# A change to a kernel

A Trainium2 kernel in Tile for eight cores. Each change is traced through the code before it is run; then its result is given, and at the end why.

## The inputs

From the reference program:

~~~python
D_MODEL = 2048
BATCH = 1
SEQ = 256
DEPTH = 1
HEAD_DIM = 128
N_HEADS_FOX = 8
N_HEADS_DIL = 8
D_FOX = N_HEADS_FOX * HEAD_DIM
D_DIL = N_HEADS_DIL * HEAD_DIM
MIX_WIDTH = D_FOX + D_DIL
D_IN_PROJ = 3 * D_FOX + N_HEADS_FOX + 3 * D_DIL
D_FF = 256 * (-(-8 * D_MODEL // (3 * 256)))
PLE_DIM = 256
Q_BLOCK = 128
DILATED_PATTERNS = ((128, 1), (512, 4), (2048, 16))
N_REL_BUCKETS = 32
REL_MAX_DISTANCE = 2048
RMS_EPS = 1e-6
NEG_INF = -1e30
kernel_name = "hybrid_fox_dilated_macaron_block"
_drawn_inputs = setup_float32
def setup_float32(seed: int = 0) -> dict:
    key = jax.random.key(0)
    ks = jax.random.split(key, 24)
    nrm = lambda k, shape, s: jax.random.normal(k, shape, jnp.float32) * s
    gain = lambda k: 1.0 + 0.05 * jax.random.normal(k, (DEPTH, D_MODEL), jnp.float32)
    return {
        "x": nrm(ks[0], (BATCH, SEQ, D_MODEL), 1.0),
        "p": nrm(ks[1], (DEPTH, BATCH, SEQ, PLE_DIM), 1.0),
        "norm_ffn1": gain(ks[2]),
        "ffn1_w_gate": nrm(ks[3], (DEPTH, D_MODEL, D_FF), D_MODEL ** -0.5),
        "ffn1_w_up": nrm(ks[4], (DEPTH, D_MODEL, D_FF), D_MODEL ** -0.5),
        "ffn1_w_down": nrm(ks[5], (DEPTH, D_FF, D_MODEL), D_FF ** -0.5),
        "norm_mix": gain(ks[6]),
        "w_in": nrm(ks[7], (DEPTH, D_MODEL, D_IN_PROJ), D_MODEL ** -0.5),
        "b_f": 2.0 + nrm(ks[8], (DEPTH, N_HEADS_FOX), 0.1),
        "w_o": nrm(ks[9], (DEPTH, MIX_WIDTH, D_MODEL), MIX_WIDTH ** -0.5),
        "norm_ffn2": gain(ks[10]),
        "ffn2_w_gate": nrm(ks[11], (DEPTH, D_MODEL, D_FF), D_MODEL ** -0.5),
        "ffn2_w_up": nrm(ks[12], (DEPTH, D_MODEL, D_FF), D_MODEL ** -0.5),
        "ffn2_w_down": nrm(ks[13], (DEPTH, D_FF, D_MODEL), D_FF ** -0.5),
        "norm_ple": gain(ks[14]),
        "w_ple_gate": nrm(ks[15], (DEPTH, D_MODEL, D_MODEL), D_MODEL ** -0.5),
        "w_ple_proj": nrm(ks[16], (DEPTH, PLE_DIM, D_MODEL), PLE_DIM ** -0.5),
        "rel_table": nrm(ks[17], (N_REL_BUCKETS, N_HEADS_DIL), 0.5),
        "norm_final": 1.0 + 0.05 * jax.random.normal(ks[18], (D_MODEL,), jnp.float32),
    }
def setup_float32(seed=0):
    import zlib
    import numpy as np
    out = dict(_drawn_inputs(seed))
    spreads = {}
    factors = {'norm_ffn1': 2.674,
     'b_f': 24.752,
     'norm_ffn2': 3.314,
     'norm_ple': 52.91,
     'norm_mix': 6.443}
    for name, (base, spread) in spreads.items():
        noise = np.random.default_rng([zlib.crc32(name.encode()), seed]).standard_normal(out[name].shape)
        drawn = base * np.exp(spread * noise) if base else spread * noise
        out[name] = __import__('jax').numpy.asarray(drawn.astype(out[name].dtype))
    for name, factor in factors.items():
        out[name] = (out[name] * factor).astype(out[name].dtype)
    return out
def setup_inputs():
    return {k: jnp.asarray(v).astype(jnp.bfloat16) for k, v in setup_float32(0).items()}
~~~

## The kernel

This version passes the check below. Parts that the changes do not touch are left out, as marked.

~~~python
import math
import numpy as np
import concourse.bass as bass
from concourse import mybir
from concourse.libnrt import PhysicalAddress, get_dma_mask_from_physical, logical_to_physical_core_id
BF = mybir.dt.bfloat16
F32 = mybir.dt.float32
FH = mybir.dt.float16
HS = 1.0 / 16
ALU = mybir.AluOpType
ACTF = mybir.ActivationFunctionType
PE = mybir.EngineType.PE
POOL = mybir.EngineType.Pool
D, S, FF = 2048, 256, 704
# ... lines 15 to 18 left out
def input_shard_spec():
    col = (None, None, CORES)
    row = (None, CORES, None)
    return {
        "ffn1_w_gate": col, "ffn1_w_up": col, "ffn1_w_down": row,
        "ffn2_w_gate": col, "ffn2_w_up": col, "ffn2_w_down": row,
        "w_ple_gate": col, "w_ple_proj": col,
        "norm_mix": (None, CORES), "norm_ffn2": (None, CORES), "norm_ple": (None, CORES),
        "norm_final": (CORES,), "w_o": row,
    }
def _peers(arm):
    me = arm.logical % 8
    base = arm.logical - me
    ps = int(arm) % 128
    out = []
    for r in range(8):
        pd = logical_to_physical_core_id(base + r, arm.node_id_4, trn_type="TRN2")
        assert pd // 8 == ps // 8
        mask = sum(1 << e for e in ENGINES[(ps ^ pd) % 8])
        assert mask & ~get_dma_mask_from_physical(ps, pd) == 0
        out.append((r, PhysicalAddress.from_phys(pd), mask))
    return me, out
def _bucket(d):
    me, nb, mx = 16, 32, 2048
    dd = np.maximum(d, 1).astype(np.float32)
    large = me + (np.log(dd / np.float32(me)) / np.float32(math.log(mx / me)) * np.float32(nb - me)).astype(np.int32)
    large = np.minimum(large, nb - 1)
    return np.where(d < me, d, large)
def kernel(tc, ins, outs):
    nc = tc.nc
    pe, act, dve, pool_e, sp = nc.tensor, nc.scalar, nc.vector, nc.gpsimd, nc.sync
    out = outs[0]
    pid = sp.partition_id()
    u = np.arange(383) - 127
    dist = 128 - u
    oh = np.zeros((2, 32, 384), np.float32)
    for m in range(383):
        if dist[m] >= 0:
            oh[1, _bucket(np.array([dist[m]]))[0], m] = 1.0
    p_i, j_i = np.arange(128)[:, None], np.arange(256)[None, :]
    dd = 128 + p_i - j_i
    cnt = ((dd >= 0) & (dd <= 128)).astype(int) + ((dd >= 0) & (dd % 4 == 0)) + ((dd >= 0) & (dd % 16 == 0))
    lnc = np.where(cnt > 0, np.log(np.maximum(cnt, 1)), -1e30)
    causal = np.where(dd >= 0, 0.0, -1e30)
    k_i, q_i = np.arange(128)[:, None], np.arange(128)[None, :]
    tri = np.concatenate([-(k_i <= q_i).astype(np.float32), -np.ones((128, 128))], axis=1)
    import ml_dtypes
    base_d = nc.inline_tensor(np.stack([causal, lnc]).astype(np.float32), name="cbase")
    tri_d = nc.inline_tensor(np.stack([tri, 0 * tri]).astype(np.float16), name="ctri")
    oh_d = nc.inline_tensor(oh.astype(ml_dtypes.bfloat16), name="conehot")
    id_d = nc.inline_tensor(np.eye(128).astype(ml_dtypes.bfloat16), name="cident")
    from contextlib import ExitStack
# ... lines 71 to 77 stand in the diff
        DR = ctx.enter_context(tc.tile_pool(name="dr", bufs=1, space=bass.MemoryType.DRAM))
        def mm(shape=(128, 512), dt=F32):
            return MM.tile(list(shape), dt, name="mmt", tag="mm")
        def aux(shape=(128, 512), dt=F32):
            return AUX.tile(list(shape), dt, name="auxt", tag="aux")
        kind = pid // 4
        Sync = mybir.DependencyInfo(mybir.DependencyClass.Sync, mybir.DependencyReason.SCHED_ONLY)
        window = []
        def load(o, i, paced=0):
            d = sp.dma_start(out=o, in_=i)
# ... lines 88 to 93 stand in the diff
        xt = [xt2[:, h, :] for h in range(2)]
        load(xt[0], ins["x"][0, 0:128, :])
        g1r = P.tile([16, 128], BF, name="g1r")
        act.dma_start(out=g1r[:], in_=ins["norm_ffn1"][0, :].rearrange("(k p) -> k p", p=128))
        xT2 = P.tile([128, 2, 16, 128], BF, name="xT2", tag="xT")
        xT = [xT2[:, h, :, :] for h in range(2)]
        def gu_tile(n, c):
            wg, wu = ins[f"ffn{n}_w_gate"], ins[f"ffn{n}_w_up"]
            t = WGU.tile([128, 2, 2 * FF], BF, name="wgut", tag="wgu")
            if n == 1 and c == 0:
                for k in range(2):
                    rows = slice(k * 128, (k + 1) * 128)
                    load(t[:, k, 0:FF], wg[0, rows, :])
                    load(t[:, k, FF:2 * FF], wu[0, rows, :])
                return t
            rows = slice(c * 256, (c + 1) * 256)
            load(t[:, :, 0:FF], wg[0, rows, :].rearrange("(k p) f -> p k f", p=128), 2 * (n == 2))
            load(t[:, :, FF:2 * FF], wu[0, rows, :].rearrange("(k p) f -> p k f", p=128), 2 * (n == 2))
            return t
        def down_tiles(n):
# ... lines 114 to 120 stand in the diff
            return dn
        gu1 = [gu_tile(1, 0)]
        load(xt[1], ins["x"][0, 128:256, :])
        gu1 += [gu_tile(1, c) for c in range(1, 8)]
        tcol = P.tile([32, 2], BF, name="tcol")
        bft = P.tile([128, 2], BF, name="bft")
        ohs = P.tile([32, 384], BF, name="ohs")
        hsel = (pid % 4) * 2
        with nc.allow_non_contiguous_dma(reason="two columns"):
            load(tcol[:], ins["rel_table"][:, bass.ds(hsel, 2)])
            load(bft[:], ins["b_f"][0:1, bass.ds(hsel, 2)].to_broadcast([128, 2]))
        load(ohs[:], oh_d[bass.ds(kind, 1), :, :].rearrange("o p f -> (o p) f"))
        base = P.tile([128, 256], F32, name="base")
        load(base[:], base_d[bass.ds(kind, 1), :, :].rearrange("o p f -> (o p) f"))
        tris = P.tile([128, 256], FH, name="tris")
        load(tris[:], tri_d[bass.ds(kind, 1), :, :].rearrange("o p f -> (o p) f"))
        dn1 = down_tiles(1)
        xo = [P.tile([128, 256], BF, name=f"xo{h}") for h in range(2)]
        for h in range(2):
            load(xo[h][:], ins["x"][0, h * 128:(h + 1) * 128, bass.ds(pid * 256, 256)])
        gs = P.tile([128, 3, 2], BF, name="gs")
        for i, nme in enumerate(("norm_mix", "norm_ffn2", "norm_ple")):
            load(gs[:, i, :], ins[nme][0, :].rearrange("(k p) -> p k", p=128))
        win = [P.tile([128, 8, 776], BF, name=f"win{i}") for i in range(2)]
        shift = pid * 256 + kind * 2056
        for i in range(2):
# ... lines 147 to 153 stand in the diff
        idh = P.tile([128, 128], FH, name="idh")
        dve.tensor_copy(idh[:], idb[:])
        id2 = P.tile([128, 128], BF, name="id2")
        dve.tensor_scalar(id2[:], idb[:], 2.0 * HS, None, ALU.mult)
        zeros = P.tile([128, 512], BF, name="zeros")
        dve.memset(zeros[:], 0.0)
# ... lines 160 to 179 stand in the diff
                 for i, t in enumerate(agr_f)]
# ... lines 181 to 208 stand in the diff
                dve.tensor_copy(t[:], ps[:])
                rho[h] = t
            rho, inv, rho_later = {}, {}, {}
            def turn_x(h):
                for q in range(4):
                    ps = mm([128, 512], BF) if h == 0 else aux([128, 512], BF)
                    for k in range(4):
                        kt = q * 4 + k
                        pe.transpose(ps[:, k * 128:(k + 1) * 128], xt2[:, h, kt * 128:(kt + 1) * 128], idb[:])
                    dst, src = xT[h][:, q * 4:q * 4 + 4, :], ps[:].rearrange("p (k t) -> p k t", k=4)
                    if q == 1 and h == 0:
                        dve.tensor_copy(dst, src)
                    else:
                        act.copy(dst, src)
            def warm(n):
                ps = aux()
                for _ in range(n):
                    pe.matmul(ps[:], zeros[:, 0:128], zeros[:], start=True, stop=True)
            def stats_x(h):
                sq = W2.tile([128, D], BF, name="sqx", tag="snd")
# ... lines 229 to 237 stand in the diff
            def gu_alloc():
                return [mm(), mm(), mm()]
            cuts = [(0, 512), (512, 1024), (1024, 1408)]
            def gu_step(bk, src, gu, kt):
                for b, (lo, hi) in zip(bk, cuts):
                    w = gu[kt // 2][:, kt % 2, lo:hi]
                    pe.matmul(b[:, 0:hi - lo], src(kt), w.bitcast(FH) if gu is gu1 else w, start=kt == 0, stop=kt == 15)
            def ffn_act(bk, r):
                s = W2.tile([128, FF], F32, name="silu", tag="silu")
                hh = W2.tile([128, FF], FH, name="hh", tag="hh")
                act.activation(s[:, 0:512], bk[0][:, 0:512], ACTF.Silu, scale=r[:])
                act.activation(s[:, 512:704], bk[1][:, 0:192], ACTF.Silu, scale=r[:])
                rh = W2.tile([128, 1], F32, name="rhs", tag="rhs")
                dve.tensor_scalar(rh[:], r[:], HS, None, ALU.mult)
# ... lines 252 to 260 stand in the diff
                dve.tensor_copy(hT[:, 0:3, :], ps[:, 0:3, :])
# ... lines 262 to 313 stand in the diff
                return src
            def rstd_gathered(s, h):
                ss = P.tile([128, 1], F32, name=f"ss{s}{h}")
                dve.tensor_reduce(ss[:], agr[s, h][:, :, 128],
# ... lines 318 to 327 stand in the diff
            pe.transpose(psg[:], g1r[:], idb[0:16, 0:16])
            g1f = P.tile([128, 16], F32, name="g1f")
            dve.tensor_copy(g1f[:], psg[:])
            turn_x(0)
            bkA, bkB = gu_alloc(), gu_alloc()
            stepA = lambda kt: gu_step(bkA, lambda k: xT[0][:, k, :], gu1, kt)
            stepB = lambda kt: gu_step(bkB, lambda k: xT[1][:, k, :], gu1, kt)
            for kt in range(2):
                scaled(kt)
                stepA(kt)
            turn_x(1)
            for kt in range(2):
                stepB(kt)
            for kt in range(2, 10):
                scaled(kt)
                stepA(kt)
                stepB(kt)
            for kt in range(10, 16):
                scaled(kt)
                stepA(kt)
            stats_x(0)
            hA = ffn_act(bkA, rst[0, 0])
# ... lines 350 to 367 stand in the diff
            load(pt[:], ins["p"][0, 0].rearrange("(h p) f -> p h f", p=128))
# ... lines 369 to 406 stand in the diff
            qT, rt, rpair = {}, {}, {}
            qk_cols = [(0, 256), (128, 384)]
            def vf_alloc():
# ... lines 410 to 422 stand in the diff
                rp = P.tile([128, 2], FH, name=f"rp{h}")
                dve.scalar_tensor_tensor(z[:, 0, :], b[:, 256:258], r[:], bff[:], ALU.mult, ALU.add)
                dve.scalar_tensor_tensor(z[:, 1, :], z[:, 0, :], -1.0, z[:, 0, :], ALU.mult, ALU.min)
                act.activation(z[:, 2, :], z[:, 1, :], ACTF.Exp)
                act.activation(z[:, 2, :], z[:, 2, :], ACTF.Ln, bias=1.0)
                dve.tensor_copy(rp[:, 0:1], r[:])
                dve.tensor_tensor(out=rp[:, 1:2], in0=r[:], in1=rp[:, 0:1], op=ALU.subtract)
                v = P.tile([128, 2, 128], FH, name=f"v{h}")
                act.activation(v[:].rearrange("p a b -> p (a b)"), b[:, 0:256], ACTF.Copy, scale=r[:])
                dve.scalar_tensor_tensor(z[:, 3, :], z[:, 0, :], 0.0, z[:, 2, :], ALU.min, ALU.subtract)
                dve.tensor_copy(hl[:, 0:2], z[:, 3, :])
                dve.tensor_tensor(out=hl[:, 2:4], in0=z[:, 3, :], in1=hl[:, 0:2], op=ALU.subtract)
                lfb[h], vt[h], rpair[h] = hl, v, rp
            def attn_r(h):
                ps = aux([128, 128])
                for i in range(2):
                    pe.matmul(ps[:], rpair[h][:, i:i + 1].to_broadcast([128, 128]), idh[:], start=i == 0, stop=i == 1)
                t = P.tile([128, 128], F32, name=f"rt{h}")
                act.copy(t[:], ps[:])
                rt[h] = t
                qT[h] = P.tile([128, 2, 128], FH, name=f"qT{h}")
            def attn_qk(b, h, hd):
                dve.scalar_tensor_tensor(qT[h][:, hd, :], b[:, 0, :], SCALE, rt[h][:], ALU.mult, ALU.mult)
                dve.tensor_tensor(out=kT[:, hd, h * 128:(h + 1) * 128], in0=b[:, 1, :], in1=rt[h][:], op=ALU.mult)
            def attn_scores(h):
                nk = h + 1
                n = nk * 128
                sps = aux([128, 2, 256])
                for hd in range(2):
                    pe.matmul(sps[:, hd, 0:n], qT[h][:, hd, :], kT[:, hd, 0:n], start=True, stop=False)
                    for b in range(nk):
                        for part in range(2):
                            i = part * 2 + hd
                            pe.matmul(sps[:, hd, b * 128:n], lfb[b][:, i:i + 1].to_broadcast([128, 128]),
                                      tris[:, 0:n - b * 128], start=False, stop=b == nk - 1 and part == 1)
                sm = W2.tile([128, 2, 256], F32, name="sm", tag="silu")
                nm = W2.tile([128, 2], F32, name="nm", tag="nm")
                e = W2.tile([128, 2, 256], FH, name="e", tag="hh")
                den = W2.tile([128, 2], F32, name="den", tag="den")
                rd = W2.tile([128, 2], F32, name="rd", tag="rd")
                en = W2.tile([128, 2, 256], FH, name="en", tag="en")
                for hd in range(2):
                    dve.tensor_tensor(out=sm[:, hd, 0:n], in0=sps[:, hd, 0:n], in1=bias[:, hd, 256 - n:256], op=ALU.add)
                    dve.tensor_reduce(nm[:, hd:hd + 1], sm[:, hd, 0:n], mybir.AxisListType.X, ALU.max, negate=True)
                    act.activation(e[:, hd, 0:n], sm[:, hd, 0:n], ACTF.Exp, bias=nm[:, hd:hd + 1],
                                   accum_out=den[:, hd:hd + 1])
                for hd in range(2):
                    dve.reciprocal(rd[:, hd:hd + 1], den[:, hd:hd + 1])
                    dve.tensor_scalar(en[:, hd, 0:n], e[:, hd, 0:n], rd[:, hd:hd + 1], None, ALU.mult)
                return en
            def attn_pT(h, en):
                nk = h + 1
                ps = aux([128, 4, 128], FH)
                for hd in range(2):
                    for b in range(nk):
                        pe.transpose(ps[:, hd * nk + b, :], en[:, hd, b * 128:(b + 1) * 128], idh[:])
                t = W2.tile([128, 4, 128], FH, name="pT", tag="pT")
                dve.tensor_copy(t[:, 0:nk, :], ps[:, 0:nk, :])
                act.copy(t[:, nk:2 * nk, :], ps[:, nk:2 * nk, :])
                return t
            def attn_pv(h, t):
                nk = h + 1
                ps = aux([128, 2, 128])
                for hd in range(2):
                    for b in range(nk):
                        pe.matmul(ps[:, hd, :], vt[b][:, hd, :], t[:, hd * nk + b, :], start=b == 0, stop=b == nk - 1)
                oT = W2.tile([128, 2, 128], FH, name="oT", tag="oT")
                dve.tensor_copy(oT[:, 0, :], ps[:, 0, :])
# ... lines 491 to 547 stand in the diff
            hA = ffn_act(bkA, rA)
            rB = rstd_gathered(1, 1)
            bkB = gu_alloc()
# ... lines 551 to 572 stand in the diff
                for k in range(2):
                    pe.transpose(ps[:, 2 * h + k, :], pt[:, h, k * 128:(k + 1) * 128], idb[:])
            dve.tensor_copy(pT[:].rearrange("p a b c -> p (a b) c"), ps[:])
            projh = {}
            for h in range(2):
                ps = aux([128, 256])
                for k in range(2):
                    pe.matmul(ps[:], pT[:, h, k, :], wpp[:, k, :], start=k == 0, stop=k == 1)
                projh[h] = P.tile([128, 256], F32, name=f"projh{h}")
                act.mul(projh[h][:], ps[:], 0.5)
            def x3_tokens(h):
                xb = W2.tile([128, 2, 128], BF, name="xb", tag="xb")
                pool_e.tensor_copy(xb[:], xres[2, h][:])
                ps = mm([128, 256])
                for k in range(2):
                    pe.matmul(ps[:, k * 128:(k + 1) * 128], xb[:, k, :], idb[:], start=True, stop=True)
# ... lines 589 to 626 stand in the diff
~~~

## The check

Each version is built for the chip and then run in the instruction-level simulator with its race detector on. The run must end, and the outputs must be finite and agree with the reference within bounds. A version can fail by a data race, a semaphore race, a deadlock, NaN or inf, wrong values, a read of memory that it has not written, or a refusal by the build. The simulator fills memory that was never written with NaN and refuses most reads of bytes that still belong to an earlier tile. Tile gives a tile its slot at its first write; tiles of one tag take their slots in the order in which the code first writes them, while other ready work may be reordered; a deadlock over slots is found when the kernel is built. The race detector takes semaphore waits and drains, with what follows from them, as order. Queue order serves between TensorE's matmuls and transposes, except in the row-tile case below; on another engine it does not order a compute instruction's write after an earlier compute instruction's read, whatever the distance. It also counts as data races, when nothing orders them, two engines on one PSUM bank and 32-partition quadrant, reads included; two matmuls from different row tiles of one tiling mode into one bank and quadrant; and two Pool instructions in which different Q7 cores both read or both write the same 16 partitions, the cores being counted from each operand's start partition. A wait on an engine's compute instruction covers its earlier compute instructions. Most reads of SBUF or PSUM bytes last written under another tensor's name are refused, padding included.

## Change 1, to the kernel above

~~~diff
--- before.py
+++ after.py
@@ -71,7 +71,7 @@
     with ExitStack() as ctx:
         P = ctx.enter_context(tc.sbuf_pool(name="persist", bufs=1))
         WGU = ctx.enter_context(tc.sbuf_pool(name="wgu", bufs=8))
-        WD = ctx.enter_context(tc.sbuf_pool(name="wd", bufs=6))
+        WD = ctx.enter_context(tc.sbuf_pool(name="wd", bufs=5))
         W2 = ctx.enter_context(tc.sbuf_pool(name="work", bufs=2))
         MM = ctx.enter_context(tc.psum_pool(name="mm", bufs=6))
         AUX = ctx.enter_context(tc.psum_pool(name="aux", bufs=2))
@@ -88,6 +88,11 @@
             if paced:
                 tc.add_manual_dep(d.ins, window[-paced].ins.name, Sync, reason="leave the DMA engines to the exchanges")
             window.append(d)
+        wd5 = P.tile([128, D], BF, name="wd5")
+        pool_e.memset(wd5[64:128, :], 0.0)
+        hTs = [P.tile([128, 6, 128], FH, name=f"hT{h}") for h in range(2)]
+        for h in range(2):
+            pool_e.memset(hTs[h][64:128, 5, :], 0.0)
         idb = P.tile([128, 128], BF, name="idb")
         act.dma_start(out=idb[:], in_=id_d[:, :])
         xt2 = P.tile([128, 2, D], BF, name="xt2", tag="xw")
@@ -114,7 +119,7 @@
             wdn = ins[f"ffn{n}_w_down"]
             dn = []
             for c in range(6):
-                t = WD.tile([128, D], BF, name="wdt", tag="wd")
+                t = WD.tile([128, D], BF, name="wdt", tag="wd") if c < 5 else wd5
                 n_r = 128 if c < 5 else 64
                 load(t[0:n_r, :], wdn[0, c * 128:c * 128 + n_r, :], 2 * (n == 2))
                 dn.append(t)
@@ -147,7 +152,7 @@
             rows = slice(i * 1024, (i + 1) * 1024)
             for c in range(3):
                 load(win[i][:, :, c * 256:(c + 1) * 256],
-                     ins["w_in"][0, rows, bass.ds(shift + c * 1024, 256)].rearrange("(k p) f -> p k f", p=128), 3)
+                     ins["w_in"][0, rows, bass.ds(shift + c * 1024, 256)].rearrange("(k p) f -> p k f", p=128), 2)
             with nc.allow_non_contiguous_dma(reason="two columns"):
                 load(win[i][:, :, 768:770],
                      ins["w_in"][0, rows, bass.ds(hsel + 3072, 2)].rearrange("(k p) f -> p k f", p=128))
@@ -160,20 +165,26 @@
         ones = P.tile([128, 1], BF, name="ones")
         dve.memset(ones[:], 1.0)
         rst = {}
-        def rstd_of(ss, name):
+        def rstd_of(ss, name, eng=pool_e):
             xh = P.tile([128, 2], F32, name=name + "x")
             r = P.tile([128, 1], F32, name=name)
             dve.tensor_scalar(xh[:, 0:1], ss, 1.0 / D, EPS, ALU.mult, ALU.add)
             I32 = mybir.dt.int32
             dve.tensor_scalar(r[:].bitcast(I32), xh[:, 0:1].bitcast(I32), 1, None, ALU.logical_shift_right)
-            dve.tensor_scalar(xh[:, 1:2], xh[:, 0:1], 0.5, None, ALU.mult)
-            dve.tensor_scalar(r[:].bitcast(I32), r[:].bitcast(I32), -1, 0x5F3759DF - (1 << 31), ALU.mult, ALU.add)
+            pool = eng is pool_e
+            dve.tensor_scalar(xh[:, 1:2], xh[:, 0:1], -0.5 if pool else 0.5, None, ALU.mult)
+            dve.tensor_scalar(r[:].bitcast(I32), r[:].bitcast(I32), -1, 0x5F3759DF - (0 if pool else 1 << 31), ALU.mult, ALU.add)
             for _ in range(3):
-                dve.scalar_tensor_tensor(xh[:, 0:1], r[:], xh[:, 1:2], r[:], ALU.mult, ALU.mult)
-                dve.scalar_tensor_tensor(r[:], xh[:, 0:1], 1.5, r[:], ALU.subtract, ALU.mult)
+                if pool:
+                    eng.tensor_tensor(out=xh[:, 0:1], in0=r[:], in1=r[:], op=ALU.mult)
+                    eng.tensor_scalar(xh[:, 0:1], xh[:, 0:1], xh[:, 1:2], 1.5, ALU.mult, ALU.add)
+                    eng.tensor_tensor(out=r[:], in0=r[:], in1=xh[:, 0:1], op=ALU.mult)
+                else:
+                    eng.scalar_tensor_tensor(xh[:, 0:1], r[:], xh[:, 1:2], r[:], ALU.mult, ALU.mult)
+                    eng.scalar_tensor_tensor(r[:], xh[:, 0:1], 1.5, r[:], ALU.subtract, ALU.mult)
             return r
         ag_sem = {}
-        n_ex = 14
+        n_ex = 64
         a2a_b = [P.tile([128, 8, 256], FH, name=f"a2a{h}") for h in range(2)]
         agr_f = [P.tile([128, 8, 129], F32, name=f"agr{h}") for h in range(4)]
         agr_b = [t[:].rearrange("p r c -> p (r c)").bitcast(FH if i < 2 else BF).rearrange("p (r c) -> p r c", r=8)
@@ -181,28 +192,35 @@
         a2a = {(s, h): a2a_b[h] for s in range(3) for h in range(2)}
         agr = {(s, h): agr_f[h] for s in range(3) for h in range(2)}
         fin = agr_f[2:]
+        for t in fin:
+            pool_e.memset(t[:], 0.0)
         shared = [t[:] for t in a2a_b + agr_f]
         with tc.collective(replica_groups=[list(range(8))], shared_outs=shared, sems=n_ex) as cc, \
-                tc.manual_schedule(engines={PE, mybir.EngineType.Activation, mybir.EngineType.DVE, mybir.EngineType.SP}):
+                tc.manual_schedule(engines={PE, mybir.EngineType.Activation, mybir.EngineType.DVE, mybir.EngineType.SP, POOL}):
             slot = iter(range(n_ex))
-            def exchange(dst, src_of):
-                sem = cc.sems[next(slot)]
+            def exchange(buf, dst_of, src_of, src, to=range(8)):
+                sem, sent = cc.sems[next(slot)], cc.sems[next(slot)]
                 for arm in tc.SwitchCoreId([POOL], n=512):
                     me, peers = _peers(arm)
-                    cc.remote_dma_fused([
-                        bass.RemoteDMATransfer(
-                            dma_engine_mask=m, srcs=[src_of(r)],
-                            dsts=[bass.Dst(dst[:, me, :], rid=pa.rid, pnc=pa.pnc, write_sem=sem.sem)],
-                            alu_op=bass.HOSTGEN_ALU_COPY)
-                        for r, pa, m in peers])
-                cc.wait_inc(sem, 16, acquire=[dst[:]], expected_ns=3300)
+                    out = [bass.RemoteDMATransfer(
+                        dma_engine_mask=m, srcs=[src_of(r)],
+                        dsts=[bass.Dst(dst_of(me), rid=pa.rid, pnc=pa.pnc, write_sem=sem.sem)],
+                        alu_op=bass.HOSTGEN_ALU_COPY) for r, pa, m in peers if r in to]
+                    cc.remote_dma_fused(out, local_sem=sent)
+                    cc.wait_inc(sent, 2 * len(out), acquire_for_writing=[src])
+                    if me in to:
+                        cc.wait_inc(sem, 16, acquire=[buf])
+            def send_partials(s, h, snd, p=None):
+                cols = slice(0, 256) if p is None else slice(p * 128, (p + 1) * 128)
+                exchange(a2a_b[h][:, :, cols], lambda me: a2a_b[h][:, me, cols], lambda r: snd[:, r, cols], snd[:, :, cols])
+            def send_message(buf, msgf, p=None, to=range(8)):
+                ws = slice(0, 129) if p is None else (slice(0, 64), slice(64, 129))[p]
+                exchange(buf[:, :, ws], lambda me: buf[:, me, ws], lambda r: msgf[:, ws], msgf[:, ws], to)
             def rho_of(s, h, r):
                 rb = W2.tile([128, 128], BF, name="rb", tag="rb")
                 dve.tensor_copy(rb[:], r[:].to_broadcast([128, 128]))
-                inv = P.tile([128, 1], F32, name=f"inv{s}{h}")
-                dve.reciprocal(inv[:], rb[:, 0:1])
-                return rb, inv
-            def rho_tile(s, h, rb):
+                inv[h] = P.tile([128, 1], F32, name=f"inv{s}{h}")
+                dve.reciprocal(inv[h][:], rb[:, 0:1])
                 ps = aux([128, 128])
                 pe.matmul(ps[:], rb[:], idb[:], start=True, stop=True)
                 t = P.tile([128, 128], F32, name=f"rho{h}", tag=f"rho{h}")
@@ -229,9 +247,7 @@
                 ss = P.tile([128, 1], F32, name=f"ssx{h}")
                 act.activation(sq[:], xt[h], ACTF.Square, accum_out=ss[:])
                 rst[0, h] = r = rstd_of(ss[:], f"r0{h}")
-                rb, inv[h] = rho_of(0, h, r)
-                turn_rho = lambda: rho_tile(0, h, rb)
-                rho_later[h] = turn_rho
+                rho_later[h] = lambda: rho_of(0, h, r)
             def scaled(kt):
                 w = gu1[kt // 2][:, kt % 2, :]
                 dve.tensor_scalar(w.bitcast(FH), w, g1f[:, kt:kt + 1], None, ALU.mult)
@@ -252,9 +268,9 @@
                 dve.scalar_tensor_tensor(hh[:, 0:320], bk[1][:, 192:512], rh[:], s[:, 0:320], ALU.mult, ALU.mult)
                 dve.scalar_tensor_tensor(hh[:, 320:704], bk[2][:, 0:384], rh[:], s[:, 320:704], ALU.mult, ALU.mult)
                 return hh
-            def h_transpose(hh):
+            def h_transpose(hh, h):
                 ps = aux([128, 6, 128], FH)
-                hT = W2.tile([128, 6, 128], FH, name="hT", tag="hT")
+                hT = hTs[h]
                 for k in range(6):
                     n_r = 128 if k < 5 else 64
                     pe.transpose(ps[0:n_r, k, :], hh[:, k * 128:k * 128 + n_r], idh[:])
@@ -262,52 +278,57 @@
                 act.copy(hT[:, 3:5, :], ps[:, 3:5, :])
                 act.copy(hT[0:64, 5, :], ps[0:64, 5, :])
                 return hT
-            def proj_step(n, nk, lhs, rhs, snd):
+            def proj_step(n, nk, lhs, rhs, snd, fast=False):
                 b = mm()
                 for k in range(nk):
-                    pe.matmul(b[:], lhs(k), rhs(k, n), start=k == 0, stop=k == nk - 1)
-                dst = snd[:, 2 * n:2 * n + 2, :].rearrange("p a b -> p (a b)")
-                if n % 2:
-                    act.copy(dst, b[:])
+                    w = rhs(k).rearrange("p (r b c) -> p r b c", r=8, b=2)
+                    pe.matmul(b[:].rearrange("p (r c) -> p r c", r=4), lhs(k), w[:, 4 * (n % 2):4 * (n % 2) + 4, n // 2, :],
+                              start=k == 0, stop=k == nk - 1)
+                dst = snd[:, 4 * (n % 2):4 * (n % 2) + 4, (n // 2) * 128:(n // 2 + 1) * 128]
+                src = b[:].rearrange("p (r c) -> p r c", r=4)
+                if fast:
+                    dve.tensor_copy(dst[:, 0:2, :], src[:, 0:2, :])
+                    act.copy(dst[:, 2:4, :], src[:, 2:4, :])
+                elif n % 2:
+                    act.copy(dst, src)
                 else:
-                    dve.tensor_copy(dst, b[:])
-            def down_steps(hT, dn, snd):
-                def kk(k):
-                    return 128 if k < 5 else 64
-                return [lambda n=n: proj_step(n, 6, lambda k: hT[0:kk(k), k, :],
-                                              lambda k, n: dn[k][0:kk(k), n * 512:(n + 1) * 512], snd) for n in range(4)]
+                    dve.tensor_copy(dst, src)
+            def down_steps(hT, dn, snd, fast=False):
+                return [lambda n=n: proj_step(n, 6, lambda k: hT[:, k, :], lambda k: dn[k][:], snd, fast) for n in range(4)]
             def new_send():
                 return W2.tile([128, 8, 256], FH, name="snd", tag="snd")
             xres = {}
-            def reduce_and_gather(s, h):
-                rc = a2a[s, h]
-                ps = aux([128, 2, 128])
-                for kt in range(2):
-                    if s == 0:
-                        pe.matmul(ps[:, kt, :], xo[h][:, kt * 128:(kt + 1) * 128], id2[:], start=True, stop=False)
-                    for r in range(8):
-                        pe.matmul(ps[:, kt, :], rc[:, r, kt * 128:(kt + 1) * 128], idh[:],
-                                  start=s != 0 and r == 0, stop=r == 7)
-                xr = P.tile([128, 2, 128], F32, name=f"xr{s}{h}")
-                msgf = W2.tile([128, 129], F32, name="msg", tag="msg")
-                msg = msgf[:].bitcast(FH)
-                sq = W2.tile([128, 2, 128], BF, name="sq", tag="sq")
+            msgs, sqs = {}, {}
+            def reduce_piece(s, h, p, send=True):
+                if p == 0:
+                    xres[s, h] = P.tile([128, 2, 128], F32, name=f"xr{s}{h}")
+                    msgs[h] = W2.tile([128, 129], F32, name="msg", tag="msg")
+                    sqs[h] = W2.tile([128, 2, 128], BF, name="sq", tag="sq")
+                xr, msgf, sq = xres[s, h], msgs[h], sqs[h]
+                cols = slice(p * 128, (p + 1) * 128)
+                ps = aux([128, 128])
                 if s == 0:
-                    act.mul(xr[:], ps[:], 0.5 / HS)
+                    pe.matmul(ps[:], xo[h][:, cols], id2[:], start=True, stop=False)
+                for r in range(8):
+                    pe.matmul(ps[:], a2a_b[h][:, r, cols], idh[:], start=s != 0 and r == 0, stop=r == 7)
+                if s == 0:
+                    act.mul(xr[:, p, :], ps[:], 0.5 / HS)
                 elif s == 1:
-                    dve.tensor_tensor(out=xr[:], in0=ps[:], in1=xres[s - 1, h][:], op=ALU.add)
+                    dve.tensor_tensor(out=xr[:, p, :], in0=ps[:], in1=xres[s - 1, h][:, p, :], op=ALU.add)
                 else:
-                    dve.scalar_tensor_tensor(xr[:], ps[:], 0.5 / HS, xres[s - 1, h][:], ALU.mult, ALU.add)
-                xres[s, h] = xr
-                act.activation(sq[:], xr[:], ACTF.Square)
-                for kt in range(2):
-                    dve.scalar_tensor_tensor(msg[:, kt * 128:(kt + 1) * 128], xr[:, kt, :], gsf[:, s, kt:kt + 1], rho[h][:],
-                                             ALU.mult, ALU.mult)
-                p2 = aux([128, 1])
-                for kt in range(2):
-                    pe.matmul(p2[:], sq[:, kt, :], ones[:], start=kt == 0, stop=kt == 1)
-                dve.tensor_copy(msgf[:, 128:129], p2[:])
-                exchange(agr[s, h], lambda r: msgf[:])
+                    dve.scalar_tensor_tensor(xr[:, p, :], ps[:], 0.5 / HS, xres[s - 1, h][:, p, :], ALU.mult, ALU.add)
+                act.activation(sq[:, p, :], xr[:, p, :], ACTF.Square)
+                dve.scalar_tensor_tensor(msgf[:].bitcast(FH)[:, cols], xr[:, p, :], gsf[:, s, p:p + 1], rho[h][:],
+                                         ALU.mult, ALU.mult)
+                if p == 1:
+                    p2 = aux([128, 1])
+                    for k in range(2):
+                        pe.matmul(p2[:], sq[:, k, :], ones[:], start=k == 0, stop=k == 1)
+                    dve.tensor_copy(msgf[:, 128:129], p2[:])
+                if send:
+                    send_message(agr_f[h], msgf, p)
+                elif p == 1:
+                    send_message(agr_f[h], msgf)
             def gathered(s, h):
                 def src(kt):
                     return agr_b[h][:, kt // 2, (kt % 2) * 128:(kt % 2 + 1) * 128]
@@ -318,10 +339,8 @@
                                   mybir.AxisListType.X, ALU.add)
                 r = rstd_of(ss[:], f"r{s + 1}{h}")
                 e = P.tile([128, 1], F32, name=f"re{s + 1}{h}")
-                dve.tensor_tensor(out=e[:], in0=r[:], in1=inv[h][:], op=ALU.mult)
-                if s < 2:
-                    rb, inv[h] = rho_of(s + 1, h, r)
-                    rho_later[h] = lambda: rho_tile(s + 1, h, rb)
+                pool_e.tensor_tensor(out=e[:], in0=r[:], in1=inv[h][:], op=ALU.mult)
+                rho_later[h] = lambda: rho_of(s + 1, h, r)
                 return e
             warm(10)
             psg = aux([128, 16], BF)
@@ -350,18 +369,18 @@
             stats_x(1)
             for kt in range(10, 14):
                 stepB(kt)
-            hTA = h_transpose(hA)
+            hTA = h_transpose(hA, 0)
             for kt in range(14, 16):
                 stepB(kt)
             wo = P.tile([128, 2, D], BF, name="wo", tag="xT")
             for k in range(2):
-                load(wo[:, k, :], ins["w_o"][0, k * 128:(k + 1) * 128, :], 3)
+                load(wo[:, k, :], ins["w_o"][0, k * 128:(k + 1) * 128, :], 2)
             gu2 = [gu_tile(2, c) for c in range(8)]
             dn2 = down_tiles(2)
             wpg = P.tile([128, 16, 256], BF, name="wpg", tag="xw")
             for i in range(2):
                 load(wpg[:, i * 8:(i + 1) * 8, :],
-                     ins["w_ple_gate"][0, i * 1024:(i + 1) * 1024, :].rearrange("(k p) f -> p k f", p=128), 3)
+                     ins["w_ple_gate"][0, i * 1024:(i + 1) * 1024, :].rearrange("(k p) f -> p k f", p=128), 2)
             wpp = P.tile([128, 2, 256], BF, name="wpp")
             load(wpp[:], ins["w_ple_proj"][0].rearrange("(k p) f -> p k f", p=128))
             pt = P.tile([128, 2, 256], BF, name="pt")
@@ -369,38 +388,47 @@
             gf = P.tile([128, 256], BF, name="gf")
             load(gf[:], ins["norm_final"][None, :].to_broadcast([128, 256]))
             hB = ffn_act(bkB, rst[0, 1])
-            sA = new_send()
-            dA = down_steps(hTA, dn1, sA)
-            dA[0]()
-            rho_later[0]()
-            rho_later[1]()
+            tbs = []
+            for hd in range(2):
+                tb = P.tile([32, 128], BF, name=f"tb{hd}")
+                dve.tensor_copy(tb[:], tcol[:, hd:hd + 1].to_broadcast([32, 128]))
+                tbs.append(tb)
             gsf = P.tile([128, 3, 2], F32, name="gsf")
             dve.tensor_copy(gsf[:], gs[:])
             bff = P.tile([128, 2], F32, name="bff")
             dve.tensor_copy(bff[:], bft[:])
+            sA = new_send()
+            dA = down_steps(hTA, dn1, sA)
+            dA[0]()
+            dA[1]()
+            send_partials(0, 0, sA, 0)
+            dA[2]()
+            rho_later[0]()
             vrep = W2.tile([128, 2, 383], BF, name="vrep", tag="silu")
             scr = DR.tile([128 * 766 + 512], BF, name="scr")
             for hd in range(2):
-                tb = P.tile([32, 128], BF, name=f"tb{hd}")
-                dve.tensor_copy(tb[:], tcol[:, hd:hd + 1].to_broadcast([32, 128]))
                 pv = aux([128, 384])
-                pe.matmul(pv[:], tb[:], ohs[:], start=True, stop=True)
+                pe.matmul(pv[:], tbs[hd][:], ohs[:], start=True, stop=True)
                 act.copy(vrep[:, hd, :], pv[:, 0:383])
+            dA[3]()
+            send_partials(0, 0, sA, 1)
+            hTB = h_transpose(hB, 1)
+            sB = new_send()
+            dB = down_steps(hTB, dn1, sB)
+            dB[0]()
             pool_e.dma_start(out=scr[0:128 * 766].rearrange("(p f) -> p f", f=766), in_=vrep[:].rearrange("p a b -> p (a b)"))
+            rho_later[1]()
+            dB[1]()
+            send_partials(0, 1, sB, 0)
+            reduce_piece(0, 0, 0)
+            dB[2]()
+            reduce_piece(0, 0, 1)
             toep = W2.tile([128, 2, 256], BF, name="toep", tag="sm2")
             for hd in range(2):
                 o = hd * 383 + 127
                 pool_e.dma_start(out=toep[:, hd, :], in_=scr[o:o + 128 * 765].rearrange("(p f) -> p f", f=765)[:, 0:256])
-            for st in dA[1:]:
-                st()
-            exchange(a2a[0, 0], lambda r: sA[:, r, :])
-            hTB = h_transpose(hB)
-            sB = new_send()
-            dB = down_steps(hTB, dn1, sB)
-            dB[0](); dB[1](); dB[2]()
-            reduce_and_gather(0, 0)
             dB[3]()
-            exchange(a2a[0, 1], lambda r: sB[:, r, :])
+            send_partials(0, 1, sB, 1)
             vt, lfb = {}, {}
             bias = P.tile([128, 2, 256], F32, name="bias")
             kT = P.tile([128, 2, 256], FH, name="kT")
@@ -410,13 +438,12 @@
                 return mm([128, 258])
             def vf_step(b, src, kt):
                 pe.matmul(b[:], src(kt), win[kt // 8][:, kt % 8, 512:770], start=kt == 0, stop=kt == 15)
-            def qk_head(src, hd):
-                b = mm([128, 2, 128])
-                for i in range(2):
-                    c = qk_cols[hd][i]
-                    for kt in range(16):
-                        pe.matmul(b[:, i, :], win[kt // 8][:, kt % 8, c:c + 128], src(kt), start=kt == 0, stop=kt == 15)
-                return b
+            def qk_alloc():
+                return mm([128, 2, 128])
+            def qk_part(b, src, hd, i):
+                c = qk_cols[hd][i]
+                for kt in range(16):
+                    pe.matmul(b[:, i, :], win[kt // 8][:, kt % 8, c:c + 128], src(kt), start=kt == 0, stop=kt == 15)
             def attn_lf(b, h, r):
                 z = P.tile([128, 4, 2], F32, name=f"z{h}")
                 hl = P.tile([128, 4], FH, name=f"hl{h}")
@@ -491,57 +518,67 @@
                 act.copy(oT[:, 1, :], ps[:, 1, :])
                 return oT
             def wo_steps(oT, snd):
-                return [lambda n=n: proj_step(n, 2, lambda k: oT[:, k, :], lambda k, n: wo[:, k, n * 512:(n + 1) * 512], snd)
-                        for n in range(4)]
-            rA = rstd_gathered(0, 0)
+                return [lambda n=n: proj_step(n, 2, lambda k: oT[:, k, :], lambda k: wo[:, k, :], snd) for n in range(4)]
             for hd in range(2):
                 dve.tensor_tensor(out=bias[:, hd, :], in0=toep[:, hd, :], in1=base[:], op=ALU.add)
+            reduce_piece(0, 1, 0)
+            rA = rstd_gathered(0, 0)
             srcA, srcB = gathered(0, 0), gathered(0, 1)
             vfA = vf_alloc()
-            for kt in range(16):
-                vf_step(vfA, srcA, kt)
+            for i in range(16):
+                vf_step(vfA, srcA, i)
+            qkA0 = qk_alloc()
+            qk_part(qkA0, srcA, 0, 0)
             attn_lf(vfA, 0, rA)
-            qkA0 = qk_head(srcA, 0)
+            reduce_piece(0, 1, 1)
+            qk_part(qkA0, srcA, 0, 1)
             attn_r(0)
             attn_qk(qkA0, 0, 0)
-            reduce_and_gather(0, 1)
-            qkA1 = qk_head(srcA, 1)
+            qkA1 = qk_alloc()
+            qk_part(qkA1, srcA, 1, 0)
+            qk_part(qkA1, srcA, 1, 1)
             attn_qk(qkA1, 0, 1)
+            rB = rstd_gathered(0, 1)
             vfB = vf_alloc()
-            for kt in range(6):
-                vf_step(vfB, srcB, kt)
+            for i in range(6):
+                vf_step(vfB, srcB, i)
             enA = attn_scores(0)
-            rB = rstd_gathered(0, 1)
-            for kt in range(6, 16):
-                vf_step(vfB, srcB, kt)
+            for i in range(6, 16):
+                vf_step(vfB, srcB, i)
+            pTA = attn_pT(0, enA)
+            qkB0 = qk_alloc()
+            qk_part(qkB0, srcB, 0, 0)
+            oTA = attn_pv(0, pTA)
+            qk_part(qkB0, srcB, 0, 1)
             rho_later[0]()
-            pTA = attn_pT(0, enA)
-            qkB0 = qk_head(srcB, 0)
-            oTA = attn_pv(0, pTA)
             attn_lf(vfB, 1, rB)
             sA = new_send()
             for st in wo_steps(oTA, sA):
                 st()
-            exchange(a2a[1, 0], lambda r: sA[:, r, :])
+            send_partials(1, 0, sA)
             attn_r(1)
             attn_qk(qkB0, 1, 0)
-            qkB1 = qk_head(srcB, 1)
+            qkB1 = qk_alloc()
+            qk_part(qkB1, srcB, 1, 0)
+            qk_part(qkB1, srcB, 1, 1)
             attn_qk(qkB1, 1, 1)
             enB = attn_scores(1)
             rho_later[1]()
-            reduce_and_gather(1, 0)
+            reduce_piece(1, 0, 0)
+            reduce_piece(1, 0, 1)
             pTB = attn_pT(1, enB)
             oTB = attn_pv(1, pTB)
             sB = new_send()
             for st in wo_steps(oTB, sB):
                 st()
-            exchange(a2a[1, 1], lambda r: sB[:, r, :])
+            send_partials(1, 1, sB)
             rA = rstd_gathered(1, 0)
             bkA = gu_alloc()
             srcA = gathered(1, 0)
             for kt in range(8):
                 gu_step(bkA, srcA, gu2, kt)
-            reduce_and_gather(1, 1)
+            reduce_piece(1, 1, 0, send=False)
+            reduce_piece(1, 1, 1, send=False)
             for kt in range(8, 16):
                 gu_step(bkA, srcA, gu2, kt)
             rho_later[0]()
@@ -551,22 +588,29 @@
             srcB = gathered(1, 1)
             for kt in range(6):
                 gu_step(bkB, srcB, gu2, kt)
-            hTA = h_transpose(hA)
+            hTA = h_transpose(hA, 0)
             for kt in range(6, 16):
                 gu_step(bkB, srcB, gu2, kt)
             rho_later[1]()
             hB = ffn_act(bkB, rB)
             sA = new_send()
-            for st in down_steps(hTA, dn2, sA):
-                st()
-            exchange(a2a[2, 0], lambda r: sA[:, r, :])
-            hTB = h_transpose(hB)
+            dA = down_steps(hTA, dn2, sA)
+            dA[0]()
+            dA[1]()
+            dA[2]()
+            hTB = h_transpose(hB, 1)
+            dA[3]()
+            send_partials(2, 0, sA)
             sB = new_send()
-            dB = down_steps(hTB, dn2, sB)
-            dB[0](); dB[1](); dB[2]()
-            reduce_and_gather(2, 0)
+            dB = down_steps(hTB, dn2, sB, True)
+            dB[0]()
+            dB[1]()
+            send_partials(2, 1, sB, 0)
+            dB[2]()
+            reduce_piece(2, 0, 0, send=False)
+            reduce_piece(2, 0, 1, send=False)
             dB[3]()
-            exchange(a2a[2, 1], lambda r: sB[:, r, :])
+            send_partials(2, 1, sB, 1)
             pT = P.tile([128, 2, 2, 128], BF, name="ppT")
             ps = aux([128, 4, 128], BF)
             for h in range(2):
@@ -589,38 +633,42 @@
                 x3 = W2.tile([128, 256], F32, name="x3", tag="x3")
                 dve.tensor_copy(x3[:], ps[:])
                 return x3
-            def ple(h, x3):
-                r = rstd_gathered(2, h)
+            def ple_mm(h, order):
+                src = gathered(2, h)
+                ps = mm([128, 256])
+                for i, kt in enumerate(order):
+                    pe.matmul(ps[:], src(kt), wpg[:, kt, :], start=i == 0, stop=i == 15)
+                return ps
+            def ple_out(h, ps, x3, r):
                 rh = P.tile([128, 1], F32, name=f"rh{h}")
                 dve.tensor_scalar(rh[:], r[:], 0.5, None, ALU.mult)
-                src = gathered(2, h)
-                ps = mm([128, 256])
-                for kt in range(16):
-                    pe.matmul(ps[:], src(kt), wpg[:, kt, :], start=kt == 0, stop=kt == 15)
                 t = W2.tile([128, 256], F32, name="tnh", tag="silu")
                 act.activation(t[:], ps[:], ACTF.Tanh, scale=rh[:])
                 dve.scalar_tensor_tensor(t[:], t[:], 1.0, projh[h][:], ALU.add, ALU.mult)
                 dve.tensor_tensor(out=t[:], in0=t[:], in1=x3[:], op=ALU.add)
                 msgf = W2.tile([128, 129], F32, name="fmsg", tag="msg")
-                msg = msgf[:].bitcast(BF)
                 sq = W2.tile([128, 256], BF, name="fsq", tag="fsq")
                 act.activation(sq[:], t[:], ACTF.Square, accum_out=msgf[:, 128:129])
-                dve.tensor_tensor(out=msg[:, 0:256], in0=t[:], in1=gf[:], op=ALU.mult)
-                exchange(fin[h], lambda r_: msgf[:])
+                dve.tensor_tensor(out=msgf[:].bitcast(BF)[:, 0:256], in0=t[:], in1=gf[:], op=ALU.mult)
+                send_message(fin[h], msgf, to=[0])
             def finish(h):
                 ss = P.tile([128, 1], F32, name=f"ssf{h}")
-                dve.tensor_reduce(ss[:], fin[h][:, :, 128],
-                                  mybir.AxisListType.X, ALU.add)
-                r = rstd_of(ss[:], f"rf{h}")
+                dve.tensor_reduce(ss[:], fin[h][:, :, 128], mybir.AxisListType.X, ALU.add)
+                r = rstd_of(ss[:], f"rf{h}", dve if h else pool_e)
                 o = W2.tile([128, 8, 256], BF, name="o", tag="snd")
-                dve.tensor_scalar(o[:, 0:4, :], agr_b[2 + h][:, 0:4, 0:256], r[:], None, ALU.mult)
-                sp.dma_start(out=out[0, h * 128:(h + 1) * 128, 0:1024], in_=o[:, 0:4, :].rearrange("p a b -> p (a b)"))
-                act.activation(o[:, 4:8, :], agr_b[2 + h][:, 4:8, 0:256], ACTF.Copy, scale=r[:])
-                act.dma_start(out=out[0, h * 128:(h + 1) * 128, 1024:2048], in_=o[:, 4:8, :].rearrange("p a b -> p (a b)"))
+                dve.tensor_scalar(o[:, 0:5, :], agr_b[2 + h][:, 0:5, 0:256], r[:], None, ALU.mult)
+                sp.dma_start(out=out[0, h * 128:(h + 1) * 128, 0:1280], in_=o[:, 0:5, :].rearrange("p a b -> p (a b)"))
+                act.activation(o[:, 5:8, :], agr_b[2 + h][:, 5:8, 0:256], ACTF.Copy, scale=r[:])
+                act.dma_start(out=out[0, h * 128:(h + 1) * 128, 1280:2048], in_=o[:, 5:8, :].rearrange("p a b -> p (a b)"))
+            reduce_piece(2, 1, 0)
+            reduce_piece(2, 1, 1)
             x3A = x3_tokens(0)
-            ple(0, x3A)
-            reduce_and_gather(2, 1)
+            rA = rstd_gathered(2, 0)
+            zA = ple_mm(0, range(16))
+            ple_out(0, zA, x3A, rA)
             x3B = x3_tokens(1)
+            rB = rstd_gathered(2, 1)
+            zB = ple_mm(1, [*range(0, 16, 2), *range(1, 16, 2)])
+            ple_out(1, zB, x3B, rB)
             finish(0)
-            ple(1, x3B)
             finish(1)
~~~

### Trace

1. The diff, hunk by hunk.
   - WD goes from 6 slots to 5.
   - New persistent tiles: `wd5`, whose partitions 64-127 are zeroed on Pool, and `hTs[0..1]`, whose block 5 is zeroed in the same partitions.
   - `down_tiles` uses `wd5` as chunk 5 for both FFNs.
   - Pacing of `win`, `wo` and `wpg` goes from 3 to 2.
   - `rstd_of` moves its Newton steps to Pool; `n_ex` becomes 64.
   - `fin` tiles get a memset, and POOL joins the manual schedule.
   - `exchange` gets a second semaphore, a source wait and a receiver set.
   - `rho_of` absorbs `rho_tile` and becomes lazy.
   - `h_transpose` writes `hTs`; `proj_step` permutes columns and contracts over 128 rows.
   - `reduce_and_gather` becomes `reduce_piece`.
   - The call order, the PLE split and the `finish` split change.

2. Semaphore supply. `send_partials` runs 4 times for s=0, 2 for s=1 and 3 for s=2, which is 9. Messages: 4 for s=0, 2+1 for s=1, 1+2 for s=2 and 2 final, which is 12. That is 21 exchanges with two semaphores each, 42 in all, and `n_ex = 64` covers them. Each exchange takes fresh ones, so no increments are shared. A receiver waits for 16 from 8 senders, 2 apiece, and a sender waits for `2 * len(out)`. For the final messages `to=[0]`, `len(out)` is 1 and only core 0 waits on `sem`. The counts agree.

3. Newton on Pool. With `xh[:, 1:2]` holding -0.5v, the loop forms r·r, then r²·(-0.5v)+1.5, then r times that. This is the plain positive iteration. The Vector path keeps the negated seed and `1.5 - ...` with the sign flip, three trips. The seed constant is 0x5F3759DF without the 2^31 offset, so r starts positive. Pool touches only SBUF here, and every operand is a `[128,1]` column of P tiles. Values hold.

4. Column permutation. For n=0 the weights viewed as `(r b c)` give r 0..3, b=0; for n=1 r 4..7, b=0; n=2 and n=3 give b=1. The destination is `snd[:, 4*(n%2):+4, (n//2)*128:+128]`, matching rank r and half b. After steps 0 and 1 all eight ranks have half 0, so `send_partials(0, 0, sA, 0)` sends written columns. Step 3 completes half 1. Closed.

5. Padding rows. `lhsT = hT[:, k, :]` and `dn[k][:]` now contract 128 rows for k=5. `hTs[h][64:128, 5, :]` and `wd5[64:128, :]` are zeroed under their own names, and the copies write partitions 0-63 only. The product gains zeros. Closed as to never-written bytes.

6. Who writes `wd5[0:64]` before each read? `down_tiles(1)` loads rows 640-703 of `ffn1_w_down` into it. Then, in code order:
   - `gu2 = [gu_tile(2, c) for c in range(8)]`
   - `dn2 = down_tiles(2)`
   - `hB = ffn_act(...)`
   - `dA = down_steps(hTA, dn1, sA)` and `dA[0]()`

   The second `down_tiles` call therefore writes `wd5[0:64]` with `ffn2_w_down` before any matmul reading `dn1[5]` is traced. No printed step between the two calls reads `wd5`. `dn1[5]` and `dn2[5]` are now the same tile, so the k=5 matmul of `dA[0]` reads after the second load and depends on it. In the kernel before, the six `wd` tiles were distinct and the second set merely waited for slots.

7. Can that second load be reached? WD has 5 slots, all filled by `dn1[0..4]`. The load of `dn2[0]` needs the slot of a released dn1 tile. Release follows all accessors: `dn1[0]` is read with k=0 in `dA[0]` through `dA[3]` and `dB[0]` through `dB[3]`. So `dn2[0]` cannot be written until `dB[3]` has read `dn1[0]` on TensorE; `dn2[1..4]` wait similarly.

8. Could the `wd5` load slip ahead of those loads? It is `sp.dma_start`, and SP is among the engines of `manual_schedule`, so it stands after the loads of `dn2[0..4]`. Independently, `load(..., 2 * (n == 2))` gives it `paced=2`: at c=5, `window[-2]` is the load of `dn2[3]`, and `add_manual_dep` with a Sync dependency makes it wait for that one. Either way it stands behind a load that needs a WD slot.

9. Closing the chain. The k=5 matmul of `dA[0]` waits for the second `wd5` load. That load waits for `dn2[3]` by the pacing edge. `dn2[3]` waits for the release of a dn1 tile in slot order. That release waits for `dB[3]`, which comes after `dA[0]` on TensorE, also manually ordered. The cycle is complete on every schedule. The WGU slots do not matter: `gu1` is read to the end by `stepB` up to kt 15, before these calls.

10. Remaining places, briefly. `rho_later[0]()` precedes `reduce_piece(0, 0, 0)`, and `rho_later[1]()` precedes `reduce_piece(0, 1, 0)`, so `rho` and `inv` exist. `msgs[h]` rotates over two buffers and the sent wait covers the source. `ple_mm` visits each kt once. `finish` reads ranks 0-4 and 5-7, all eight.

11. Forecast weighing. Were the order somehow free, the same aliasing would still contract FFN1's last 64 rows with FFN2's weights, giving finite wrong values. The cycle is met earlier, though: with slot waits, the pacing edge and the TensorE order, the scheduler cannot place either the `dn2` loads or `dA[0]`, and a slot deadlock is found at the build. The forecast is a deadlock.

Verdict before the run: it deadlocks (chance of passing: 4 in 100).

### Result

The version deadlocked.

~~~text
concourse.bass_interp.DeadlockException: Deadlock detected!
Tile wdt_478 (needed by I-479, InstDMACopy from kernel.py::87) is waiting for a slot of tag 'wd' of pool 'wd' (bufs=5); all of that tag's slots are held by wdt_166, wdt_168, wdt_170, wdt_172, wdt_174.
If the tiles on a line above must be live at the same time, raise bufs= for their tag or give some of them another tag.
Core 0, ins I-481, InstDMACopy from kernel.py::87 deadlocked waiting for instruction I-479, InstDMACopy from kernel.py::87 to start in instruction I-481
Core 0, ins I-483, InstDMACopy from kernel.py::87 deadlocked waiting for instruction I-479, InstDMACopy from kernel.py::87 to complete in instruction I-483
Core 0, ins I-490, InstDMACopy from kernel.py::87 deadlocked waiting for instruction I-487, InstDMACopy from kernels/tile_own_13a1a969
~~~

## Trying a fix

Steps 6 to 9 found it: both FFNs share `wd5`. `wdt_478` (I-479) is `dn2[0]`; `wdt_166` to `wdt_174` are `dn1[0..4]`. The last line is cut. Two tiles cure it. Separately, the 64-partition memsets put Pool cores 0-3 on partitions of cores 4-7; they become full-height.

~~~diff
--- before.py
+++ after.py
@@ -89,9 +89,10 @@
                 tc.add_manual_dep(d.ins, window[-paced].ins.name, Sync, reason="leave the DMA engines to the exchanges")
             window.append(d)
-        wd5 = P.tile([128, D], BF, name="wd5")
-        pool_e.memset(wd5[64:128, :], 0.0)
+        wd5 = [P.tile([128, D], BF, name=f"wd5{n}") for n in range(2)]
+        for t in wd5:
+            pool_e.memset(t[:], 0.0)
         hTs = [P.tile([128, 6, 128], FH, name=f"hT{h}") for h in range(2)]
         for h in range(2):
-            pool_e.memset(hTs[h][64:128, 5, :], 0.0)
+            pool_e.memset(hTs[h][:, 5, :], 0.0)
         idb = P.tile([128, 128], BF, name="idb")
         act.dma_start(out=idb[:], in_=id_d[:, :])
@@ -120,5 +121,5 @@
             dn = []
             for c in range(6):
-                t = WD.tile([128, D], BF, name="wdt", tag="wd") if c < 5 else wd5
+                t = WD.tile([128, D], BF, name="wdt", tag="wd") if c < 5 else wd5[n - 1]
                 n_r = 128 if c < 5 else 64
                 load(t[0:n_r, :], wdn[0, c * 128:c * 128 + n_r, :], 2 * (n == 2))
~~~

The k=5 matmuls of FFN1 now wait only for FFN1's load, so `dB[3]` can finish and free the five slots. The second tile costs 4096 bytes per partition; the printed tiles total roughly 196 KB of about 208 KiB, so it likely fits. Full-height memsets precede the loads and copies over them, which Tile orders. The untested split exchanges and Pool order could still hide a race behind the deadlock. Chance of passing: 74 in 100.

The patched version passed the check.

The pass confirms the cause; the patch cures the fault and gives up one more 4096-byte buffer per partition. No run tested the widened memsets alone, so their need is not proven; they add order, since `wd5` loads and block-5 copies in rows 0-63 now follow them. The words "wait only for FFN1's load" are false whatever the height of the memsets: those matmuls read all 128 rows, so they also wait for the memset and for `hT`. The patched version was not run on a chip.

## Why change 1 failed

Tile takes dependencies from the order in which accesses are traced: a read traced after two writes of the same bytes waits for the later one. Before the change each `down_tiles` call took six `wd` tiles of its own, so `dn2 = down_tiles(2)` could stand before `dA[0]()`: its loads waited for slots, and no FFN1 matmul read what they wrote.

On a chip. The build stops while the instructions are being ordered, so no program exists and nothing reaches a chip.

The trace in hindsight. Steps 6 to 9 decided it, and they hold. The message confirms the slot link; the matmul's wait comes from the code.

Step 11's second fault, FFN1's last 64 rows contracted with FFN2's weights, is real in this code but was not run; the patched version, with `wd5[n - 1]`, does not have it.

The pass also agrees with steps 2 to 5 and 10, as far as the simulator checks them. For step 5 it does so with the zeroing widened to all partitions, not with the half-height memsets that the step describes.

To carry over. When a rotating tile is replaced by one persistent buffer, check whether the helper that fills it is called a second time before every read of the first contents stands in the code. Any read that stands after the second call gets the second contents, and if the second load waits on anything that such a reader must release, the kernel deadlocks.
